# A change to a kernel

A Trainium2 kernel in raw Bass. Each change is traced through the code before it is run; then its result is given, and at the end why.

## The inputs

From the reference program:

~~~python
D_MODEL = 1024
BATCH = 1
SEQ = 256
DEPTH = 1
GRID_W = 64
CTX_LEN = 256
N_MIXERS = 4
N_MOD = 6
EPS = 1e-6
FFN_HIDDEN = -(-8 * D_MODEL // (3 * 256)) * 256
GLA_HEADS = 4
GLA_QK = D_MODEL // 2
GLA_VD = D_MODEL
GLA_DK = GLA_QK // GLA_HEADS
GLA_DV = GLA_VD // GLA_HEADS
GLA_RANK = 16
GLA_GATE_NORM = 16.0
GLA_CHUNK = 64
GLA_IN = 2 * GLA_QK + GLA_VD + D_MODEL + 2 * GLA_RANK
HY_SHORT = 3
HY_BANDS = 16
HY_EMB = 1 + 2 * HY_BANDS
HY_FILTER_DIM = 64
HY_DECAY_TARGET = 1e-2
HY_FAST_DECAY = 0.3
HY_SLOW_DECAY = 1.5
ML_HEADS = 4
ML_INNER = 2 * D_MODEL
ML_DH = ML_INNER // ML_HEADS
ML_BLOCK = 4
ML_NBLOCKS = ML_INNER // ML_BLOCK
ML_CONV = 3
ML_CHUNK = 64
S5_GROUP = 16
S5_GROUPS = D_MODEL // S5_GROUP
S5_STATE = 64
S5_DT_MIN = 1e-3
S5_DT_MAX = 1e-1
N_GLA = (DEPTH + 3) // N_MIXERS
N_HY = (DEPTH + 2) // N_MIXERS
N_ML = (DEPTH + 1) // N_MIXERS
N_S5 = DEPTH // N_MIXERS
DEPTH_2 = 2
HEAD_DIM = 64
ROPE_THETA = 10000.0
RMS_EPS = 1e-6
QBLK = 128
NEG_INF = -1e30
def setup_inputs(seed=0):
    out = dict(first_inputs(seed))
    for name, value in second_inputs(seed + 1).items():
        if name != "x":
            out[name + "_2"] = value
    return out
def setup_inputs(seed=0):
    import zlib
    import numpy as np
    out = dict(_drawn_inputs(seed))
    spreads = {}
    factors = {'gla_norm_g': 5.087, 'ev_q_norm_2': 7.09, 'ev_kv_norm_2': 3.753}
    for name, (base, spread) in spreads.items():
        noise = np.random.default_rng([zlib.crc32(name.encode()), seed]).standard_normal(out[name].shape)
        drawn = base * np.exp(spread * noise) if base else spread * noise
        out[name] = jnp.asarray(drawn.astype(out[name].dtype))
    for name, factor in factors.items():
        out[name] = (out[name] * factor).astype(out[name].dtype)
    return out
~~~

## The kernel

This version passes the check below. Parts that the changes do not touch are left out, as marked.

~~~python
from contextlib import ExitStack
import numpy as np
import concourse.bass as bass
from concourse import mybir
ACT = mybir.ActivationFunctionType
ALU = mybir.AluOpType
F32 = mybir.dt.float32
F32R = mybir.dt.float32r
BF16 = mybir.dt.bfloat16
U32 = mybir.dt.uint32
AX = mybir.AxisListType.X
P = 128
SEQ = 256
NT = SEQ // P
D = 1024
KD = D // P
# ... lines 17 to 21 left out
FF = 2816
FFC = FF // P
# ... lines 24 to 26 left out
NA_H, MLA_H, OD_H = 8, 8, 16
# ... lines 28 to 80 left out
def program(nc, a, out):
    with ExitStack() as ctx:
        def sb(name, shape, dt=F32):
            return ctx.enter_context(nc.sbuf_tensor(name, shape, dt))
        def sem(name):
            return ctx.enter_context(nc.semaphore(name))
        bank = [ctx.enter_context(nc.psum_tensor(f"bank{i}", [P, 512], F32)) for i in range(8)]
# ... lines 88 to 91 left out
        def over(name, where, at, words):
            return nc.alloc_sbuf_tensor_at(name, [P, words], F32R, offset=areas[where] + 4 * at)
        pool = area("weight_pool", POOL)
        work = area("work", 21504)
# ... lines 96 to 117 left out
        def view(t, at, *dims):
            n = 1
            for d in dims:
                n *= d
            v = t[:, at:at + n]
            if len(dims) == 2:
                return v.rearrange("p (a b) -> p a b", b=dims[1])
            if len(dims) == 3:
                return v.rearrange("p (a b c) -> p a b c", b=dims[1], c=dims[2])
            if len(dims) == 4:
                return v.rearrange("p (a b c d) -> p a b c d", b=dims[1], c=dims[2], d=dims[3])
            return v
        def dilated(v):
            return v.rearrange("p (a m s) -> p s m a", m=4, s=4)
        def by_sma(v):
            return v.rearrange("p (s m a) -> p s m a", m=4, s=4)
# ... lines 134 to 137 left out
        gla_high = [over(f"gla_w{j}_high", "weight_pool", 14336 + SLOT * j, SLOT) for j in range(2)]
        gla_low = [over(f"gla_slot{j}_low", "weight_pool", SLOT * j, SLOT) for j in range(SLOTS)]
        G1 = view(work, 0, 2, GH, 512)
        G2 = view(work, 4096, 2, GH, 512)
        qd = view(work, 8192, 2, GH, SEQ)
        kd = view(work, 10240, 2, GH, SEQ)
# ... lines 144 to 147 left out
        qT = view(work, 14336, GH, SEQ)
        vG = view(work, 15360, 4, GLA_V)
        rG = view(work, 19456, NT, D)
        keT = view(hTs, 0, 2, GH, 4, P)
        reset = work[:, 19200:21504]
# ... lines 153 to 159 stand in the diff
            return work[:, 4096 + at:4608 + at] if i < 4 else xn[:, 0, at:at + 512] if i < 8 else hTs[:, at:at + 512]
        def slice_bank(i, turned):
            return bank[(0 if 4 <= i < 8 else 4) + 2 * turned + i % 2]
        def slice_weights(i, k):
            if i == 10:
                return view(work, 16384, KD, 512)[:, k, :]
            return pv(L["mod", i, k // 4])[:, k % 4, :]
        hT = view(hTs, 0, KD, SEQ)
        normT = view(work, 16384, KD, SEQ)
        act_a = view(work, 16384, 2, 512)
        act_s = view(work, 19456, 2, 512)
# ... lines 171 to 179 stand in the diff
        odW = [[over(f"od_w{j}_{w}", where, at + 3072 * i, 3072) for i, w in enumerate(("high", "low"))]
               for j, (where, at) in enumerate((("weight_pool", 9216), ("work", 6656)))]
        evC = [[over(f"ev_c{i}_{w}", where, at + step * i, 1664) for w, where, at, step in (("high", "work", 8192, 2048), ("low", "weight_pool", 12288, 1664))]
# ... lines 183 to 185 left out
        evW = [[over(f"ev_w{i}_high", "work" if i < 5 else "normed", hi, SLOT), over(f"ev_w{i}_low", "weight_pool", lo, SLOT)] for i, (lo, hi) in enumerate(EV_CHUNKS)]
        nabias = view(work, 0, NA_H, NT, SEQ)
        qkN = view(work, 4096, 8, SEQ)
        vN = view(work, 6144, NT, NA_H * HD)
        vM = view(work, 7168, NT, MLA_H * HD)
        qM = view(work, 8192, MLA_H, SEQ)
        kM = view(work, 10240, MLA_H, SEQ)
# ... lines 193 to 207 left out
        odT = view(work, 12800, KD, SEQ)
        frow = consts[:, C_OM:C_OM + D]
        na_mask = view(consts, C_NM, NT, SEQ)
# ... lines 211 to 213 left out
        place = view(consts, C_PM, NT, SEQ)
        gmask = consts[:, C_GM:C_GM + 2 * P].bitcast(U32).rearrange("p (z i) -> p z i", z=2)
        names = """c_loaded vecs_loaded consts_loaded x_loaded ctx_loaded small_loaded gain_loaded gate_w_loaded table_copied bias_loaded final_loaded stored
            pool_zeroed zero_ready silc_zeroed dve_init vec_ps vec_cols silu_done mod_rows mod_loaded mod_copied mod_turned mod_cols eff_ready
# ... lines 218 to 224 stand in the diff
            mk_ps mk_out mv_ps mv_out mq_ps mq_rot mqT_ps mqT_out bias_ready
            s_ps max_ready prob_ready prob_scaled pT_ps pT_ready pv_ps o_out
            od_ps od_raw od_v rot_ready qkT_ps qkT_out out_ready
            w_used out_used act_chain dve_chain""".split()
        s = {n: sem(n) for n in names}
        class Load:
            pass
        loads, landed = [], {}
        def plan(key, at, parts, free, ring=None):
            e = Load()
            size = sum(int(np.prod(sh)) for _, sh, _ in parts)
# ... lines 236 to 245 stand in the diff
                    e.after[b.free[0]] = max(b.free[1], e.after.get(b.free[0], 0))
            loads.append(e)
            return e
        def pv(e, i=0):
            off, sh, _ = e.parts[i]
            return view(pool, e.at + off, *sh)
# ... lines 252 to 264 left out
        L = {}
# ... lines 266 to 273 left out
        def ring_weights(c):
# ... lines 275 to 277 left out
            if len(key) == 2:
                ring_chunk(key, (KD, 256), gin[:, :, col + 256 * i:col + 256 * i + 256], GLA_USED[c])
# ... lines 280 to 288 left out
        for i in (8, 9):
            for half in range(2):
                L["mod", i, half] = plan(f"mod{i}_{half}", 4096 * (i - 8) + 2048 * half,
                                         [(0, (4, 512), mod_v[:, 4 * half:4 * half + 4, i, :])], ("mod_rows", i + 1),
                                         ring=f"w_ring{2 * (i - 8) + half}")
# ... lines 294 to 299 stand in the diff
            if f == 2:
                for half in range(2):
                    L["mod", 11, half] = plan(f"mod11_{half}", 8192 + 2048 * half,
                                              [(0, (4, 512), mod_v[:, 4 * half:4 * half + 4, 11, :])], ("mod_rows", 12),
                                              ring=f"w_ring{(4, 0)[half]}")
            L["ffn"].append(plan(f"ffn{f % FF_RING}", FB * (f % FF_RING),
                                 [(0, (KD, P), fin[:, :, 0, f, :]), (1024, (KD, P), fin[:, :, 1, f, :]),
                                  (2048, (D,), fout[:, f, :])], ("loD_ready", f + 1), ring=f"w_ffn{f % FF_RING}"))
        L["c"] = plan("ev_c", 12288, [(0, (KD, 416), evin[:, :, 1536:1952])], ("c_ps", 2), ring="w_ring0")
        for i in range(4):
            L["qk", i] = plan(f"ev_qk{i}", (15616, 0, 2048, 4096)[i], [(0, (KD, 256), evin[:, :, 256 * i:256 * i + 256])], ("qk_ps", 2 * i + 2), ring=f"w_ring{i + 1}")
        L["va"] = plan("ev_v", 6144, [(0, (KD, 512), evin[:, :, 1024:1536])], ("vn_ps", 2), ring="w_ffn0")
        L["ukv"] = plan("ev_ukv", 10240, [(0, (1, 1024), ukv)], ("mv_ps", 2), ring="w_ffn1")
        L["uq"] = plan("ev_uq", 11264, [(0, (2, 768), uq)], ("mq_ps", 4), ring="w_ffn2")
# ... lines 314 to 357 left out
        U_OD = NA_H + MLA_H
        @block.sync
        def _(sp):
            def fetch(e):
                for name, value in e.after.items():
                    sp.wait_ge(s[name], value)
                for off, sh, src in e.parts:
                    sp.dma_start(view(pool, e.at + off, *sh), src).then_inc(e.sem, 16)
            def fetch_ring(bundles, ring, parts_of, first=0):
# ... lines 367 to 369 left out
                with sp.Fori(0, rounds - 1) as i:
                    for j in range(ring):
                        e = bundles[j]
                        sp.wait_ge(s[e.free[0]], i * ring + e.free[1])
                        for (off, sh, _), src in zip(e.parts, parts_of(i + 1, j)):
                            sp.dma_start(view(pool, e.at + off, *sh), src).then_inc(e.sem, 16)
# ... lines 376 to 391 left out
            sp.dma_start(view(work, 16384, KD, 512), mod_v[:, :, 10, :]).then_inc(s["mod_loaded"], 16)
# ... lines 393 to 409 left out
        def _(g):
# ... lines 411 to 421 left out
            def gate_rows(n):
                g.wait_ge(s["eff_ready"], 3 + 2 * n)
                g.dma_start(gates[n].rearrange("(k p) -> p k", p=P), eff[:, 3 + n, :], allow_slow_non_contiguous=True).then_inc(s["rows_out"], 16)
                g.wait_ge(s["rows_out"], 16 * n + 16)
                g.dma_start(rows[:, n, :], gates[n].partition_broadcast(P)).then_inc(s["rows_in"], 16)
            g.wait_ge(s["gain_loaded"], 16)
            g.wait_ge(s["silu_r"], 4)
            for t in range(NT):
# ... lines 430 to 435 stand in the diff
            gate_rows(1)
            g.wait_ge(s["w_used"], FFC)
            for t in range(NT):
# ... lines 439 to 448 left out
            g.wait_ge(s["o_out"], 8 + OD_PAIRS)
            g.dma_start(frow, a["norm_final_2"].partition_broadcast(P)).then_inc(s["final_loaded"], 16)
        @block.scalar
        def _(act):
# ... lines 453 to 469 left out
            def mod_copy(i):
# ... lines 471 to 473 left out
                act.activation(slice_rows(i), slice_bank(i, 0)[:, :], ACT.Copy).then_inc(s["mod_copied"], 1)
            def norm_stats(n, src, ready, count, before=None):
# ... lines 476 to 478 left out
                for t in range(NT):
# ... lines 480 to 482 left out
                    act.activation(stat[:, at + 2:at + 3], stat[:, at:at + 1], ACT.Sqrt, bias=eps, scale=1.0 / D).then_inc(s["std_ready"], 1)
# ... lines 484 to 497 left out
            def raw_square(n, t, count):
                act.wait_ge(s["res_ready"], count)
                at = NS + 6 * n + t
                act.activation(work[:, 20480:20480 + D], res[:, t, :], ACT.Square, accum_out=stat[:, at:at + 1]).then_inc(s["mean_ready"], 1)
# ... lines 502 to 509 left out
            def high(dst, e, off, landed_at, done):
                act.wait_ge(e.sem, landed_at)
                act.activation(dst[:, :], pool[:, e.at + off:e.at + off + dst.shape[1]], ACT.Copy).then_inc(s[done], 1)
# ... lines 513 to 520 left out
            def gla_split_high(c):
                e = L[GLA_CHUNKS[c]]
                act.wait_ge(e.sem, e.value)
                if c >= 2:
                    act.wait_ge(s[GLA_USED[c - 2][0]], GLA_USED[c - 2][1])
                act.activation(gla_high[c % 2][:, :], pool[:, e.at:e.at + SLOT], ACT.Copy).then_inc(s["gla_hi"], 1)
# ... lines 527 to 576 left out
                   .then_inc(s["silu_r"], 1)
            for zh in range(1, 8, 2):
                act.wait_ge(s["keT_ps"], zh + 1)
# ... lines 580 to 585 stand in the diff
            for t in range(NT):
                act.wait_ge(s["o_sum"], 2 * t + 2)
                act.activation(stat[:, 24 + 4 * t:28 + 4 * t], stat[:, 16 + 4 * t:20 + 4 * t], ACT.Sqrt, bias=eps, scale=1.0 / GDV)\
# ... lines 589 to 601 stand in the diff
            high(ffD[0][0], ffn[0], 2048, ffn[0].value, "hiD_ready")
            def y_stats(n, t):
                act.wait_ge(*((s["y_half"], n + 1) if t == 0 else y_done(n)))
                for b in (2 * t, 2 * t + 1):
                    act.activation(work[:, 20480 + 512 * (b % 2):20992 + 512 * (b % 2)], bank[b][:, :], ACT.Square,
                                   accum_out=stat[:, 32 + b:33 + b]).then_inc(s["y_square"], 1)
                act.wait_ge(s["y_square"], 4 * n + 2 * t + 2)
                chain(act.activation(stat[:, 36 + t:37 + t], stat[:, 33 + 2 * t:34 + 2 * t], ACT.Identity, bias=eps, scale=1.0 / D))
                act.activation(stat[:, 38 + t:39 + t], stat[:, 32 + 2 * t:33 + 2 * t], ACT.Sqrt, bias=stat[:, 36 + t:37 + t], scale=1.0 / D)\
                   .then_inc(s["y_std"], 1)
# ... lines 612 to 619 left out
            act.wait_ge(s["out_used"], 2)
            high(ffU[1][0], ffn[1], 0, ffn[1].value, "hiU_ready")
            def ffn_step(f, j, n_up, n_down, landed_at):
                act.wait_ge(s["ff_ps"], f + 1)
# ... lines 624 to 626 left out
                if n_up:
                    e = ffn[(j + 2) % FF_RING]
                    high(ffU[j % 2][0], e, 0, landed_at + STEP_F * ((j + 2) // FF_RING), "hiU_ready")
                if n_down:
# ... lines 631 to 633 left out
                    high(ffD[(j + 1) % 2][0], e, 2048, landed_at + STEP_F * ((j + 1) // FF_RING), "hiD_ready")
            STEP_F = 16 * 3
            for f in range(FF_RING):
                ffn_step(f, f, True, True, STEP_F)
            with act.Fori(0, FF_LOOPS - 1) as i:
                for j in range(FF_RING):
# ... lines 640 to 649 stand in the diff
                y_stats(1, t)
            raw_square(3, 0, 3)
            raw_high(3, lambda k: vecB[:, VB_MIX + k:VB_MIX + k + 1])
            raw_square(3, 1, 4)
            act.activation(stat[:, NS + 20:NS + 22], stat[:, NS + 18:NS + 20], ACT.Sqrt, bias=eps, scale=1.0 / D).then_inc(s["std_ready"], 1)
            def ev_high(i):
# ... lines 656 to 658 left out
                high(evW[i][0], e, SLOT * max(i - 4, 0), e.value, "ev_hi")
# ... lines 660 to 681 left out
            for t in range(NT):
                act.wait_ge(s["mv_ps"], t + 1)
                act.activation(vM[:, t, :], bank[2 + t][:, :], ACT.Copy).then_inc(s["mv_out"], 1)
            act.activation(stat[:, 92:93], eps, ACT.Exp)
            def exp_unit(u, j, halves, scale, col):
# ... lines 687 to 694 left out
                ins.then_inc(s["prob_ready"], 1)
            def turned_unit(u, j, free):
# ... lines 697 to 699 left out
                act.activation(probT[:, j % 2, :], bank[5 + j % 2][:, :], ACT.Copy).then_inc(s["pT_ready"], 1)
            def ev_exp(u):
# ... lines 702 to 709 left out
                ins.then_inc(s["prob_ready"], 1)
            def ev_turned(u):
# ... lines 712 to 714 left out
                act.activation(evT[:, u % 4, :], bank[5 + u % 2][:, :], ACT.Copy).then_inc(s["pT_ready"], 1)
            for q in range(U_OD // 2 + 1):
# ... lines 717 to 721 left out
                if q == 0:
                    act.wait_ge(s["vn_ps"], 2)
                    act.activation(vN[:, 1, :], bank[7][:, :], ACT.Copy, scale=stat[:, NS + 23:NS + 24]).then_inc(s["vn_act"], 1)
# ... lines 725 to 729 left out
            act.wait_ge(s["o_out"], 8)
# ... lines 731 to 734 left out
            def mlp(l):
                first, per = L["mlp", l], 16 * 2
                def step(r, j, n_up, n_down):
                    st = r * MLP_RING + (FFC + 16 * l + j)
                    act.wait_ge(s["ff_ps"], st + 1)
# ... lines 740 to 762 left out
            act.activation(stat[:, NS + 32:NS + 34], stat[:, NS + 30:NS + 32], ACT.Sqrt, bias=eps, scale=1.0 / D).then_inc(s["std_ready"], 1)
            def od_values(m, par, g, t):
# ... lines 765 to 769 left out
                act.activation(raw[:, t, :], bank[t][:, 0:256], ACT.Copy, scale=stat[:, 93 + t:94 + t]).then_inc(s["od_raw"], 1)
                act.activation(vO[:, par, g, t, :], bank[t][:, 256:384], ACT.Copy, scale=stat[:, 93 + t:94 + t]).then_inc(s["od_v"], 1)
            def od_turned(m, par, g):
                act.wait_ge(s["qkT_ps"], 3 * m + (g + 1))
                act.activation(qkT[:, par, g, :], bank[2][:, :], ACT.Copy).then_inc(s["qkT_out"], 1)
            def od_col(par, j):
                return lambda _: rsum[:, 32 + 4 * par + j:33 + 4 * par + j]
            def od_pair(m, n, pm, pn):
                u = None if n is None else 4 * n + U_OD
                if m is not None:
                    od_high(m, pm, 1, ("w_used", FFC + 16) if isinstance(m, int) and m == 0 else ("od_ps", 6 * m))
                    if n is None:
                        act.activation(stat[:, 92:93], eps, ACT.Exp)
                        act.wait_ge(s["place_ps"], 1)
                        act.activation(stat[:, 93:95], bank[3][:, 0:2], ACT.Copy).then_inc(s["place_ready"], 1)
# ... lines 785 to 828 left out
        def _(dve):
# ... lines 830 to 868 left out
            def low(dst, whole, high, done):
                dve.tensor_tensor(dst, whole, high.bitcast(F32), ALU.subtract).then_inc(s[done], 1)
# ... lines 871 to 938 left out
            def gate_to_ends(z):
# ... lines 940 to 942 left out
                dve.tensor_tensor(G1[:, z, :, 0:256], ends[:, :, whole:whole + 1].to_broadcast([P, GH, 256]),
                                  G2[:, z, :, 0:256], ALU.subtract).then_inc(s["d_ready"], 1)
                dve.tensor_tensor(lat_chunks(G1[:, z]), ends[:, :, 4:8].unsqueeze(3).to_broadcast([P, GH, 4, CHUNK]),
                                  lat_chunks(G2[:, z]), ALU.subtract).then_inc(s["d_ready"], 1)
# ... lines 947 to 1004 left out
            for z in range(2):
                for u in range(2):
                    dve.wait_ge(s["sT_ps"], 2 * z + u + 1)
# ... lines 1008 to 1014 left out
            for j in range(4):
                for z in range(2):
                    dve.wait_ge(s["upd_ps"], 2 * j + z + 1)
# ... lines 1018 to 1045 left out
                                                   in0=bank[2 * t + h // 2][:, GDV * (h % 2):GDV * (h % 2) + GDV],
                                                   scalar=stat[:, 8 + 4 * t + h:9 + 4 * t + h],
                                                   in1=rG[:, t, GDV * h:GDV * h + GDV], op0=ALU.mult, op1=ALU.mult)
                ins.then_inc(s["og_ready"], 1)
# ... lines 1050 to 1062 stand in the diff
            def gated(n, t):
                if t == 0:
                    dve.wait_ge(s["rows_in"], 16 * n + 16)
                for h in range(2):
                    dve.wait_ge(s["y_square"], 4 * n + 2 * t + h + 1)
                    dve.tensor_tensor(xn[:, t, 512 * h:512 * h + 512], bank[2 * t + h][:, :], rows[:, n, 512 * h:512 * h + 512], ALU.mult)\
                       .then_inc(s["y_gated"], 1)
            def gated_update(n, t):
                dve.wait_ge(s["y_std"], 2 * n + t + 1)
                chain(dve.reciprocal(stat[:, 86 + t:87 + t], stat[:, 38 + t:39 + t]))
                dve.wait_ge(s["y_gated"], 4 * n + 2 * t + 2)
                dve.scalar_tensor_tensor(out=res[:, t, :], in0=xn[:, t, :], scalar=stat[:, 86 + t:87 + t], in1=res[:, t, :],
                                         op0=ALU.mult, op1=ALU.add).then_inc(s["res_ready"], 1)
                dve.wait_ge(s["res_ready"], 2 * n + t + 1)
# ... lines 1077 to 1105 left out
                chain.enter(i, 2 * FF_RING)
                for j in range(FF_RING):
                    ffn_step(i * FF_RING + (FF_RING + j), j, True, True)
# ... lines 1109 to 1116 stand in the diff
                    dve.wait_ge(s["hT_hi"], RAW_HI[n] + i + 1)
                    for k in (2 * b, 2 * b + 1):
                        src = turned_bank(n, b)[:, 256 * (k - 2 * b):256 * (k - 2 * b) + 256]
                        ins = dve.scalar_tensor_tensor(out=hT2[1][:, k, :], in0=src, scalar=gain(k),
                                                       in1=hT2[0][:, k, :].bitcast(F32), op0=ALU.mult, op1=ALU.subtract)
# ... lines 1122 to 1181 left out
            for t in range(NT):
                for hf in range(2):
# ... lines 1184 to 1186 left out
                    dst = qtm[:, t, 4 * hf:4 * hf + 4, :]
                    dve.tensor_copy(dst[:, :, 0:NOPE], src[:, :, 0:NOPE]).then_inc(s["mq_rot"], 1)
                    rotate(dst[:, :, NOPE:MQ], src[:, :, NOPE:MQ], mrope[:, t], 4, ROPE, rt, lambda ins: ins.then_inc(s["mq_rot"], 1))
# ... lines 1190 to 1197 left out
            def neg_max(u, j, src, halves, scale, addend):
                dve.wait_ge(s["s_ps"], u + 1)
                v = bank[3 + j % 2][:, :].rearrange("p (a k) -> p a k", a=halves)
                dst = stat[:, 48 + 2 * (j % 4):48 + 2 * (j % 4) + halves]
                if addend is not None:
                    if not isinstance(u, int) or u >= 2:
                        dve.wait_ge(s["prob_ready"], u - 1)
                    sc = score[:, j % 2, :].rearrange("p (a k) -> p a k", a=halves)
                    chain(dve.scalar_tensor_tensor(out=sc, in0=v, scalar=scale, in1=addend, op0=ALU.mult, op1=ALU.add))
                    dve.tensor_reduce(dst, sc, AX, ALU.max, negate=True).then_inc(s["max_ready"], 1)
                else:
                    chain(dve.tensor_reduce(dst, v, AX, ALU.max, negate=True))
                    dve.tensor_scalar(dst, dst, scale, None, ALU.mult).then_inc(s["max_ready"], 1)
            def ev_max(u):
                dve.wait_ge(s["s_ps"], u + 1)
                v = bank[EV_SCORE[u % 4]][:, :].rearrange("p (a k) -> p a k", a=2)
                dst = stat[:, 48 + 2 * (u % 4):50 + 2 * (u % 4)]
                if u < MLA_H:
                    chain(dve.tensor_reduce(dst, v, AX, ALU.max, negate=True))
                    dve.tensor_scalar(dst, dst, MQ ** -0.5, None, ALU.mult).then_inc(s["max_ready"], 1)
                    return
                dve.wait_ge(s["bias_ready"], NA_H)
                dve.wait_ge(s["prob_ready"], u - 1)
                sc = score[:, u % 2, :].rearrange("p (a k) -> p a k", a=2)
                chain(dve.scalar_tensor_tensor(out=sc, in0=v, scalar=HD ** -0.5, in1=nabias[:, u - MLA_H], op0=ALU.mult, op1=ALU.add))
                dve.tensor_reduce(dst, sc, AX, ALU.max, negate=True).then_inc(s["max_ready"], 1)
            def ev_scale(u):
                dve.wait_ge(s["prob_ready"], u + 1)
# ... lines 1226 to 1230 left out
            def ev_out(p):
                dve.wait_ge(s["pv_ps"], p + 1)
                dve.tensor_copy(oT[:, (p + 4) % 8, :], bank[EV_OUT[p % 2]][:, 0:SEQ]).then_inc(s["o_out"], 1)
# ... lines 1234 to 1249 left out
            def update(n, t):
                dve.wait_ge(*((s["y_half"], n + 1) if t == 0 else y_done(n)))
# ... lines 1252 to 1259 left out
                ins.then_inc(s["res_ready"], 1)
                dve.wait_ge(s["res_ready"], 2 * n + t + 1)
# ... lines 1262 to 1308 left out
            def od_scale(u, par, j):
                dve.wait_ge(s["prob_ready"], u + 1)
# ... lines 1311 to 1314 left out
            def od_out(n):
                dve.wait_ge(s["pv_ps"], 2 * n + (PV0 + 2))
                dve.tensor_copy(dilated(odT[:, n, :]), by_sma(bank[7][:, 0:SEQ])).then_inc(s["o_out"], 1)
# ... lines 1318 to 1360 left out
        def _(pe):
            mm = pe.matmul
            def landed_wait(e):
                pe.wait_ge(e.sem, e.value)
# ... lines 1365 to 1378 left out
            def turn_raw(n, order=None):
                for t in range(NT):
                    pe.wait_ge(s["res_ready"], 2 * (n - 2) + t + 1)
# ... lines 1382 to 1391 left out
            def mod_slice(i):
                if i >= 2:
                    pe.wait_ge(s["mod_copied"], i - 1)
                for k in range(KD):
                    if i == 10:
                        pe.wait_ge(s["mod_loaded"], 16)
                    elif k % 4 == 0:
                        landed_wait(L["mod", i, k // 4])
# ... lines 1400 to 1433 left out
            for zh in range(8):
                if zh >= 4:
                    pe.wait_ge(s["gate_in"], zh - 3)
                mm(bank[zh % 4][:, :], wgate[:, P * zh:P * zh + P], glrT, start=True, stop=True).then_inc(s["gate_ps"], 1)
# ... lines 1438 to 1442 left out
            def gla_part(w, j, k0, kn, tokens, weights):
                for k in range(k0, k0 + kn):
                    pair = [x[:, k, tokens] for x in gla_tokens], [x[:, k - k0, weights] for x in w]
# ... lines 1446 to 1490 left out
            for z in range(2):
                for u in range(2):
# ... lines 1493 to 1497 left out
                    ins.then_inc(s["sT_ps"], 1)
# ... lines 1499 to 1510 left out
            def context_state(z):
# ... lines 1512 to 1515 left out
                ins.then_inc(s["upd_ps"], 1)
            def state_updates(j):
                pe.wait_ge(s["state_ready"], 2 * j)
                for h in range(GH):
                    for z in range(2):
# ... lines 1521 to 1524 left out
                        if h == GH - 1:
                            ins.then_inc(s["upd_ps"], 1)
# ... lines 1527 to 1536 left out
            def in_chunk(h, banks):
                for b in banks:
                    for z in range(2):
                        ins = mm(bank[b][:, GDV * h:GDV * h + GDV], sT[:, z, b % 2, 2 * h + b // 2, :],
                                 vG[:, 2 + b // 2, GDV * (2 * (b % 2) + h):GDV * (2 * (b % 2) + h) + GDV], start=(h == 0 and z == 0), stop=False,
                                 skip_group_check=True)
# ... lines 1543 to 1556 left out
            def turn_mixed(n, src, ready=None):
                for t in range(NT):
                    if ready:
                        pe.wait_ge(s[ready], t + 1)
                    for b in range(4):
                        for k in (2 * b, 2 * b + 1):
                            ins = pe.transpose(bank[4 + b][:, 256 * (k - 2 * b) + P * t:256 * (k - 2 * b) + P * t + P],
# ... lines 1564 to 1601 stand in the diff
            mod_turn(11)
            pe.wait_ge(s["mod_cols"], 12)
            turn_tokens(2, xn)
            def zero_banks():
# ... lines 1606 to 1618 stand in the diff
                    pe.wait_ge(s["ff_mid"], f - 1)
                for g in range(2):
                    for n, k in enumerate(K_ORDER):
                        if n % 2 == 0 and g == 0:
                            pe.wait_ge(s["hT_lo"], n // 2 + 1)
                        ins = split_mm(bank[4 + j % 2][:, 256 * g:256 * g + 256],
                                       both(ffU[j % 2], lambda x: x[:, 1024 * g + P * k:1024 * g + P * k + P]),
                                       both(hT2, lambda x: x[:, k, :]), n == 0, n == KD - 1)
                ins.then_inc(s["ff_ps"], 1)
            def ffn_down(f, j, last=False):
                pe.wait_ge(s["ff_mid"], f + 1)
                pe.wait_ge(s["loD_ready"], f + 1)
                for b in range(4):
                    ins = split_mm(bank[b][:, :], both(mid2, lambda x: x[:, j % 2, P * (b // 2):P * (b // 2) + P]),
                                   both(ffD[j % 2], lambda x: x[:, 512 * (b % 2):512 * (b % 2) + 512]), False, last, running=True)
                    if last and b == 1:
                        ins.then_inc(s["y_half"], 1)
# ... lines 1636 to 1697 left out
            def latent_keys():
                pe.wait_ge(s["cT_dve"], 1)
                pe.wait_ge(s["qk_dve"], 4)
                landed_wait(L["ukv"])
# ... lines 1702 to 1705 left out
            def latent_queries():
                landed_wait(L["uq"])
# ... lines 1708 to 1725 left out
            def latent_values():
                pe.wait_ge(s["mk_out"], MLA_H)
                for t in range(NT):
                    mm(bank[2 + t][:, :], cT[:, 2, P * t:P * t + P], wk[:, :, NOPE:], start=True, stop=True).then_inc(s["mv_ps"], 1)
# ... lines 1730 to 1743 left out
            def ev_scores(p):
                if p >= 2:
                    pe.wait_ge(s["prob_ready"], 2 * p - 2)
# ... lines 1747 to 1764 left out
            def ev_attend(p):
                pe.wait_ge(s["pT_ready"], 2 * p + 2)
                if p >= 2:
                    pe.wait_ge(s["o_out"], p - 1)
# ... lines 1769 to 1782 left out
            def ev_out(t, k0, kn):
                for k in range(k0, k0 + kn):
                    e = L["eo", k // 4]
                    landed_wait(e)
                    pe.wait_ge(s["o_out"], (k + 4) % 8 + 1)
# ... lines 1788 to 1791 left out
            for q in range(1, U_OD // 2 + 1):
# ... lines 1793 to 1795 left out
                if q == U_OD // 2 - 1:
                    pe.wait_ge(s["prob_ready"], U_OD - 2)
# ... lines 1798 to 1810 left out
            pe.wait_ge(s["o_out"], 7)
            ev_out(1, 4, 4).then_inc(s["out_used"], 1)
            ev_out(0, 2, 2).then_inc(s["y_half"], 1)
            ev_out(1, 0, 4).then_inc(s["out_used"], 1)
            def mlp(l):
                def up(st, j):
# ... lines 1817 to 1825 left out
                    ins.then_inc(s["ff_ps"], 1)
                def down(st, j, last=False):
                    pe.wait_ge(s["ff_mid"], st + 1)
                    pe.wait_ge(s["loD_ready"], st + 1)
                    for t in range(NT):
# ... lines 1831 to 1834 left out
                        if last and t == 0:
                            ins.then_inc(s["y_half"], 1)
# ... lines 1837 to 1878 left out
            def od_scores(u, par, t):
                pe.wait_ge(s["prob_ready"], u)
# ... lines 1881 to 1893 left out
            def od_attend(u, par, t, n):
                pe.wait_ge(s["pT_ready"], u + 2)
                if t == 0:
                    pe.wait_ge(s["o_out"], n + 8)
# ... lines 1898 to 1903 left out
            def od_out(t, k0, kn):
                for k in range(k0, k0 + kn):
                    e = L["oo", k // 4]
                    if t == 0 and k % 4 == 0:
                        landed_wait(e)
                    pe.wait_ge(s["o_out"], 8 + k + 1)
# ... lines 1910 to 1913 left out
            def od_last(n, pn):
# ... lines 1915 to 1932 left out
                pe.wait_ge(s["pT_ready"], U_OD + 4 * OD_PAIRS)
                od_out(1, 0, 4).then_inc(s["out_used"], 1)
                od_out(0, 7, 1).then_inc(s["y_half"], 1)
                od_out(1, 4, 4).then_inc(s["out_used"], 1)
# ... lines 1937 to 1999 left out
~~~

## The check

Each version is built for the chip and then run in the instruction-level simulator with its race detector on. The run must end, and the outputs must be finite and agree with the reference within bounds. A version can fail by a data race, a semaphore race, a deadlock, NaN or inf, wrong values, a read of memory that it has not written, or a refusal by the build. The simulator fills memory that was never written with NaN and refuses most reads of bytes that still belong to an earlier tile.

## Change 1, to the kernel above

~~~diff
--- before.py
+++ after.py
@@ -153,7 +153,10 @@
         states = view(work, 4096, 2, 2, GH, GDV)
         og = view(work, 0, NT, D)
         oT = view(hTs, 2048, KD, SEQ)
-        ogT = view(work, 2048, KD, SEQ)
+        ogT2 = [view(over(f"mixed_{w}", "work", at, 2048), 0, KD, SEQ) for w, at in (("high", 8192), ("low", 12288))]
+        GO_HIGH = [("weight_pool", 16384), ("weight_pool", 17408), ("work", 10240), ("work", 11264), ("work", 14336), ("hT", 1024), ("hT", 2048), ("hT", 3072)]
+        goH = [over(f"gla_out{k}_high", where, at, D) for k, (where, at) in enumerate(GO_HIGH)]
+        goL = [over(f"gla_out{k}_low", "weight_pool", 8192 + D * k, D) for k in range(KD)]
         rows = view(work, 6144, 2, D)
         def slice_rows(i):
             at = 512 * (i % 2)
@@ -171,9 +174,9 @@
         hT2 = [view(over(f"hT_{w}", "hT", 2048 * i, 2048), 0, KD, SEQ) for i, w in enumerate(("high", "low"))]
         mid2 = [view(over(f"hidden_{w}", "work", 17408 + 1024 * i, 1024), 0, 2, 512) for i, w in enumerate(("high", "low"))]
         ffU = [[over(f"ffn_up{j}_{w}", "work", at + 2048 * i, 2048) for i, w in enumerate(("high", "low"))]
-               for j, at in enumerate((10240, 0))]
+               for j, at in enumerate((0, 10240))]
         ffD = [[over(f"ffn_down{j}_{w}", "work", at + 4096 + 1024 * i, 1024) for i, w in enumerate(("high", "low"))]
-               for j, at in enumerate((10240, 0))]
+               for j, at in enumerate((0, 10240))]
         mlU = [[over(f"mlp_up{j}_{w}", "work", 8192 * j + 2048 * i, 2048) for i, w in enumerate(("high", "low"))] for j in range(2)]
         mlD = [[over(f"mlp_down{j}_{w}", "work", 8192 * j + 4096 + 2048 * i, 2048) for i, w in enumerate(("high", "low"))]
                for j in range(2)]
@@ -218,7 +221,7 @@
             std_ready mean_ready root_ready row_ps row_out ev_hi ev_lo place_ps place_ready xn_ready xT_ps hT_act hT_dve
             glr_ps glr_ready gate_ps gate_in gate_ln gate_sum exp_b decay_ready d_ready exp_d kd_ready ke_ready
             gla_hT_hi gla_hT_lo gla_hi gla_lo half_used proj_ps proj_out silu_r gr_ready keT_ps keT_act keT_dve sT_ps sT_ready upd_ps state_ready inter_ps o_ps o_sq o_sum o_std og_ready
-            ogT_ps ogT_act ogT_dve rows_out rows_in y_half y_square y_gated y_std res_ready
+            go_hi go_lo go_lo_dve ogT_ps ogT_hi ogT_lo rows_out rows_in y_half y_square y_gated y_std res_ready
             hiU_ready loU_ready hiD_ready loD_ready od_hi od_lo hT_hi hT_lo
             ff_ps ff_act ff_mid
             c_ps c_std c_ready cT_ps cT_act cT_dve kpe_ready qk_ps qk_dve vn_ps vn_act vn_dve
@@ -236,10 +239,11 @@
             assert at + size <= POOL, key
             e.at, e.size, e.parts, e.free = at, size, parts, free
             name = ring or f"w_{key}"
-            if name not in landed:
-                landed[name] = [sem(name), 0]
-            landed[name][1] += 16 * len(parts)
-            e.sem, e.value = landed[name][0], landed[name][1]
+            if parts[0][2] is not None:
+                if name not in landed:
+                    landed[name] = [sem(name), 0]
+                landed[name][1] += 16 * len(parts)
+                e.sem, e.value = landed[name][0], landed[name][1]
             e.after = {}
             for b in loads:
                 if b.at < at + size and at < b.at + b.size:
@@ -294,6 +298,7 @@
         plan("gla_split", 10240, [(0, (8192,), None)], ("proj_ps", 20))
         for i in range(2):
             L["go", i] = plan(f"gla_out{i}", [8192, 12288][i], [(0, (4, D), gout[:, 4 * i:4 * i + 4, :])], ("out_used", i + 1))
+        plan("gla_out_high", 16384, [(0, (2048,), None)], ("out_used", 2))
         FB = 3072
         L["ffn"] = []
         for f in range(FFC):
@@ -430,6 +435,11 @@
                 for h in range(GH):
                     v = rG[:, t, GDV * h:GDV * h + GDV]
                     g.tensor_tensor(v, v, gnrow[:, :], ALU.mult).then_inc(s["gr_ready"], 1)
+            for k in range(6):
+                g.wait_ge(s["go_hi"], k + 1)
+                e = L["go", k // 4]
+                g.tensor_tensor(goL[k][:, :], pool[:, e.at + D * (k % 4):e.at + D * (k % 4) + D], goH[k][:, :].bitcast(F32), ALU.subtract)\
+                 .then_inc(s["go_lo"], 1)
             g.wait_ge(s["table_copied"], 16)
             g.wait_ge(s["o_ps"], 1)
             gate_rows(0)
@@ -580,6 +590,14 @@
                 act.activation(keT[:, zh // GH, zh % GH], bank[zh % 4][:, :].rearrange("p (t d) -> p t d", t=4), ACT.Copy)\
                    .then_inc(s["keT_act"], 1)
             act.activation(stat[:, 92:93], eps, ACT.Sqrt)
+            def gla_out_high(k):
+                high(goH[k], L["go", k // 4], D * (k % 4), L["go", k // 4].value, "go_hi")
+            act.wait_ge(s["sT_ps"], 4)
+            for k in range(5):
+                gla_out_high(k)
+            act.wait_ge(s["upd_ps"], 8)
+            for k in range(5, KD):
+                gla_out_high(k)
             act.wait_ge(s["o_ps"], 1)
             for b in range(4):
                 act.activation(work[:, 12288 + 512 * b:12800 + 512 * b], bank[b][:, :], ACT.Square).then_inc(s["o_sq"], 1)
@@ -589,13 +607,9 @@
                    .then_inc(s["o_std"], 1)
             mod_copy(8)
             mod_copy(9)
-            def turn_evac(n, dst, order):
-                for b in (0, 2):
-                    act.wait_ge(s["ogT_ps"], 4 * n + b + 1)
-                    for k in (2 * b, 2 * b + 1):
-                        ins = act.activation(order(dst[:, k, :]), by_sma(bank[4 + b][:, 256 * (k - 2 * b):256 * (k - 2 * b) + 256]), ACT.Copy)
-                    ins.then_inc(s["ogT_act"], 1)
-            turn_evac(0, ogT, by_sma)
+            for b in range(4):
+                act.wait_ge(s["ogT_ps"], b + 1)
+                act.activation(ogT2[0][:, 2 * b:2 * b + 2, :], bank[4 + b][:, :].rearrange("p (k t) -> p k t", k=2), ACT.Copy).then_inc(s["ogT_hi"], 1)
             ffn = L["ffn"]
             act.wait_ge(s["og_ready"], 2)
             high(ffU[0][0], ffn[0], 0, ffn[0].value, "hiU_ready")
@@ -640,10 +654,10 @@
                     ffn_step(i * FF_RING + (FF_RING + j), j, True, True, i * STEP_F + 2 * STEP_F)
             for f in range(FF_LOOPS * FF_RING, FFC):
                 ffn_step(f, f % FF_RING, f + 2 < FFC, f + 1 < FFC, (FF_LOOPS + 1) * STEP_F)
-                if f >= FFC - 3 and f < FFC - 1:
-                    half = f - (FFC - 3)
+                if f == FFC - 3 or f == FFC - 1:
+                    half = (f - (FFC - 3)) // 2
                     if half:
-                        act.wait_ge(s["ff_ps"], FFC - 1)
+                        act.wait_ge(s["ff_ps"], FFC)
                     high(evC[half][0], L["c"], 1664 * half, L["c"].value, "ev_hi")
             act.activation(stat[:, 92:93], eps, ACT.Sqrt)
             for t in range(NT):
@@ -1050,13 +1064,13 @@
             mod_reduce(8)
             mod_reduce(9)
             dve.wait_ge(s["mod_cols"], 10)
-            def turn_evac(n, dst, order):
-                for b in (1, 3):
-                    dve.wait_ge(s["ogT_ps"], 4 * n + b + 1)
-                    for k in (2 * b, 2 * b + 1):
-                        ins = dve.tensor_copy(order(dst[:, k, :]), by_sma(bank[4 + b][:, 256 * (k - 2 * b):256 * (k - 2 * b) + 256]))
-                    ins.then_inc(s["ogT_dve"], 1)
-            turn_evac(0, ogT, by_sma)
+            for k in (6, 7):
+                dve.wait_ge(s["go_hi"], k + 1)
+                e = L["go", 1]
+                low(goL[k][:, :], pool[:, e.at + D * (k - 4):e.at + D * (k - 4) + D], goH[k][:, :], "go_lo_dve")
+            for b in range(4):
+                dve.wait_ge(s["ogT_hi"], b + 1)
+                low(ogT2[1][:, 2 * b:2 * b + 2, :], bank[4 + b][:, :].rearrange("p (k t) -> p k t", k=2), ogT2[0][:, 2 * b:2 * b + 2, :], "ogT_lo")
             ffn = L["ffn"]
             low_weights(ffU[0], ffn[0], 0, "hiU_ready", 1, "loU_ready")
             low_weights(ffD[0], ffn[0], 2048, "hiD_ready", 1, "loD_ready")
@@ -1109,8 +1123,8 @@
             chain.leave(FF_LOOPS - 1)
             for f in range(FF_LOOPS * FF_RING, FFC):
                 ffn_step(f, f % FF_RING, f + 2 < FFC, f + 1 < FFC)
-                if f >= FFC - 3 and f < FFC - 1:
-                    half = f - (FFC - 3)
+                if f == FFC - 3 or f == FFC - 1:
+                    half = (f - (FFC - 3)) // 2
                     low_weights(evC[half], L["c"], 1664 * half, "ev_hi", half + 1, "ev_lo")
             def raw_low(n, gain):
                 for i, b in enumerate(RAW_ORDER):
@@ -1564,38 +1578,36 @@
                                                src[:, t, P * k:P * k + P], ident)
                         if t == NT - 1:
                             ins.then_inc(s["ogT_ps"], 1)
-            def out_product(n, keys, srcT, order=(0, 1)):
-                def part(e, i, b, kk):
-                    k = 4 * order[i] + kk
-                    return mm(bank[b][:, :], srcT[:, k, P * (b // 2):P * (b // 2) + P], pv(e)[:, kk, 512 * (b % 2):512 * (b % 2) + 512],
-                              start=(i == 0 and kk == 0), stop=(i == 1 and kk == 3))
-                if n:
-                    pe.wait_ge(s["prob_ready"], U_OD)
-                    pe.wait_ge(s["o_out"], 7)
-                else:
-                    pe.wait_ge(s["ogT_act"], 2)
-                    pe.wait_ge(s["ogT_dve"], 2)
-                e = L[keys[order[0]]]
-                landed_wait(e)
-                for kk in range(4):
-                    for b in range(4):
-                        ins = part(e, 0, b, kk)
-                ins.then_inc(s["out_used"], 1)
-                e = L[keys[order[1]]]
-                landed_wait(e)
-                if n:
-                    pe.wait_ge(s["o_out"], 8)
-                for b in range(4):
-                    for kk in range(4):
-                        ins = part(e, 1, b, kk)
-                    if b == 1:
-                        ins.then_inc(s["y_half"], 1)
-                ins.then_inc(s["out_used"], 1)
+            def split_mm(out_, left, right, start, stop, running=False):
+                flag = {"skip_group_check": True} if running or not (start or stop) else {}
+                mm(out_, left[0], right[0], start=start, stop=False, **flag)
+                mm(out_, left[0], right[1], start=False, stop=False, **flag)
+                return mm(out_, left[1], right[0], start=False, stop=stop, **flag)
+            def both(pair, pick):
+                return [pick(x) for x in pair]
             mod_turn(8)
             mod_turn(9)
             pe.wait_ge(s["mod_cols"], 10)
             turn_mixed(0, og, "og_ready")
-            out_product(0, [("go", 0), ("go", 1)], ogT)
+            def out_part(k, b):
+                t, h = b // 2, b % 2
+                return split_mm(bank[b][:, :], both(ogT2, lambda x: x[:, k, P * t:P * t + P]),
+                                both((goH[k], goL[k]), lambda x: x[:, 512 * h:512 * h + 512]), k == 0, k == KD - 1)
+            for k in range(4):
+                pe.wait_ge(s["ogT_lo"], k // 2 + 1)
+                pe.wait_ge(s["go_lo"], k + 1)
+                for b in range(4):
+                    ins = out_part(k, b)
+            ins.then_inc(s["out_used"], 1)
+            pe.wait_ge(s["ogT_lo"], 4)
+            pe.wait_ge(s["go_lo"], 6)
+            pe.wait_ge(s["go_lo_dve"], 2)
+            for b in range(4):
+                for k in range(4, KD):
+                    ins = out_part(k, b)
+                if b == 1:
+                    ins.then_inc(s["y_half"], 1)
+            ins.then_inc(s["out_used"], 1)
             mod_slice(10)
             mod_slice(11)
             mod_turn(10)
@@ -1606,13 +1618,6 @@
                 for b in range(4):
                     mm(bank[b][:, :], zero[:, 0:P], zero[:, :], start=True, stop=False, skip_group_check=True)
             zero_banks()
-            def split_mm(out_, left, right, start, stop, running=False):
-                flag = {"skip_group_check": True} if running or not (start or stop) else {}
-                mm(out_, left[0], right[0], start=start, stop=False, **flag)
-                mm(out_, left[0], right[1], start=False, stop=False, **flag)
-                return mm(out_, left[1], right[0], start=False, stop=stop, **flag)
-            def both(pair, pick):
-                return [pick(x) for x in pair]
             def ffn_up(f, j):
                 pe.wait_ge(s["loU_ready"], f + 1)
                 if not isinstance(f, int) or f >= 2:
~~~

### Trace

1. Hunks in order.
 - Views: `ogT` goes. `ogT2` is at work 8192 and 12288 (2048 words each). `goH` holds eight 1024-word tiles: pool 16384 and 17408, work 10240, 11264 and 14336, hT 1024, 2048 and 3072. `goL[k]` is at pool 8192+1024k.
 - `ffU`/`ffD` swap bases: j=0 at work 0, j=1 at work 10240.
 - Semaphores: `go_hi go_lo go_lo_dve ogT_hi ogT_lo` replace `ogT_act ogT_dve`.
 - `plan`: a semaphore is made only if the part has a source. A new reservation covers pool 16384..18432 until `out_used` 2.
 - GpSimd: six subtractions into goL[0..5].
 - ACT: eight high copies, four bank copies, and evC half 1 moved to f=21.
 - DVE: lows of goL[6,7], four lows of ogT2, and evC half 1 moved.
 - PE: `out_product` becomes three-term `out_part`; `split_mm` and `both` move up.

2. Are pool 16384..18432 free when ACT writes goH[0], goH[1]? `gla_high[1]` ends there, since `gla_split` covers 10240..18432 until `proj_ps` 20. ACT has `act.wait_ge(s["sT_ps"], 4)`. The sT products come after the projections in PE's program, and the Trainium skill says matmuls start and complete in program order. The lows read from gla_high precede the projections that used them. Later loads there inherit `("out_used", 2)` from the reservation. Closed.

3. goH[2,3] cover 10240..12288, exactly `kd` (2*4*256=2048). The scores are the printed role of kd, and `sT_ps` counts 2*z+u+1 up to 4, so all are done. goH[4] covers 14336..15360, exactly `qT`, the source from which qd is made before sT. ACT has also passed `keT_ps` 8 by then, from zh=7. Some producers and readers are in omitted lines; nothing printed reads either buffer after sT.

4. goH[5..7] cover hT 1024..4096, inside `keT` (2*4*4*128=4096 words). Readers are context_state and state_updates. ACT waits `upd_ps` 8; DVE's loop waits 2*j+z+1, whose last value is 8, so eight is the full consumed count. Does slice 8 or 9 collide? `slice_rows` gives `hTs[:, at:at+512]` with at 0 or 512, so it ends at 1024, below goH[5]. Closed.

5. goL aliases the raw go weights: L["go",0] at 8192 and L["go",1] at 12288 with D*(k%4) give 8192+1024k. The subtraction is in place with identical addresses and order. For k=0, GpSimd waits `go_hi` 1, set after ACT read raw 0 and wrote goH[0]. For k=5 it waits 6. DVE does k=6,7 at pool 12288+1024*(k-4), waiting 7 and 8. ACT waits `e.sem` at `e.value` for the DMA landing, which carries over to the others. All operands are SBUF, legal for GpSimd, and elements stay in their own partitions. Each semaphore has one incrementing engine, so no wait can be met by another's increment.

6. Can ACT now stall for ever on the go loads? It needs them before `o_sq`, earlier than before. Go 0 waits `proj_ps` 20 and older pool frees, which precede sT. The sync order at lines 376 to 390 is left out; a load held by `og_ready` ahead of the go fetch would make a cycle. The plan order puts go before the ffn loads, and the printed work-16384 load stands at line 391. No printed line makes the cycle. GpSimd waits `go_hi` 6, then `o_ps` and gate_rows(0); ACT needs no GpSimd result newer than gr_ready in that stretch. PE's upd 8 rests on DVE state work and keT copies already issued. No cycle is visible.

7. Mixed transpose. `turn_mixed` raises `ogT_ps` once per bank at t=1. ACT copies bank 4+b as [P,2,256]; transposes wrote 256*(k-2b)+128*t, so token order matches, and the removed by_sma was on both sides. DVE then reads the same bank only after `ogT_hi` b+1, so ACT and DVE never share a bank: ACT may be on 5 while DVE is on 4. PE meanwhile writes banks 0..3. VectorE takes one PSUM input plus one SBUF input, legal. ogT2 high covers qd, dead after o; low covers 12288..14336, the Square scratch, whose o_sum read is earlier and complete because ACT waited `o_sum` before og could exist.

8. Product. For k=0 on bank 0: wait ogT_lo 1, go_lo 1; the first matmul has start=True, the other two start=False. k=0..3 runs over four banks, then `out_used` 1. Then ogT_lo 4, go_lo 6, go_lo_dve 2; k=4..7 per bank, stop at k=7, `y_half` after bank 1, `out_used` 2. Each bank holds only one open group, so no `first_mm` clears another's bits. goH has the needed high for each k, since each go_lo implies its go_hi. The old values of banks 0..3 were consumed before `og_ready`, which turn_mixed waits. Increments number the same as before. Afterwards mod_slice(10) writes bank 4; ogT_lo 4 already covers its ACT and DVE readers.

9. The swap: does ffU[0][0] at 0..2048 overwrite og while PE transposes it? `act.wait_ge(s["og_ready"], 2)` alone would not protect it, but ACT's preceding loop waited `ogT_ps` 4, meaning all transposes completed. Low 2048..4096 follows via hiU_ready. ffD[0] at 4096..6144 replaces states, read before o; `rows` starts at 6144. ffU[1][0] at 10240 covers goH[2,3] and waits `out_used` 2; its low at 12288 covers ogT2 low and waits the high. ffD[1] at 14336 covers goH[4] and follows `ff_ps` 1. hT2 over goH[5..7] is written after turn_tokens, which PE issues after the product. Closed.

10. evC[1] high is at 10240..11904, now under ffU[1]. FFC=22; the last user is f=21, odd. ACT writes it at f=21 after `ff_ps` 22, and (21-19)//2=1 gives half 1. Half 0 at f=19 targets 8192..9856, ogT2 high, long dead. DVE uses the same indices. At f=20 neither engine does a half, and no later PE step before ev_lo needs it, so no stall.

11. `plan`: gla_split no longer has e.sem; it and gla_out_high are not put in L, so no printed line fetches them. e.at, e.size and e.free are still set. The pool end 18432 was already asserted by gla_split. `split_mm` is defined before out_part. Whether omitted lines still name `turn_evac` or `ogT_act` cannot be seen; nothing printed does.

12. Forecast: no fault found. The riskiest access is ffU[0][0] over og, closed by ACT's `act.wait_ge(s["ogT_ps"], b + 1)` at b=3. The residue is the unseen sync order and the exact layout of ke. A pass is expected.

Verdict before the run: it passes the check (chance of passing: 79 in 100).

### Result

The version passed the check. It also gave the right result on a Trainium2 chip.

## Why change 1 passed

A near version read memory that it had not written, or went out of bounds:

~~~text
RuntimeError: Attempt to read data for sbuf tensor mixed_low_59 (id: 35) accessed memory that's potentially conflicting with
  - ffn_up0_low_81 (line 93, 
~~~

From that version to this one:

~~~diff
--- before.py
+++ after.py
@@ -154,5 +154,5 @@
         og = view(work, 0, NT, D)
         oT = view(hTs, 2048, KD, SEQ)
-        ogT2 = [view(over(f"mixed_{w}", "work", at, 2048), 0, KD, SEQ) for w, at in (("high", 2048), ("low", 12288))]
+        ogT2 = [view(over(f"mixed_{w}", "work", at, 2048), 0, KD, SEQ) for w, at in (("high", 8192), ("low", 12288))]
         GO_HIGH = [("weight_pool", 16384), ("weight_pool", 17408), ("work", 10240), ("work", 11264), ("work", 14336), ("hT", 1024), ("hT", 2048), ("hT", 3072)]
         goH = [over(f"gla_out{k}_high", where, at, D) for k, (where, at) in enumerate(GO_HIGH)]
@@ -175,7 +175,7 @@
         mid2 = [view(over(f"hidden_{w}", "work", 17408 + 1024 * i, 1024), 0, 2, 512) for i, w in enumerate(("high", "low"))]
         ffU = [[over(f"ffn_up{j}_{w}", "work", at + 2048 * i, 2048) for i, w in enumerate(("high", "low"))]
-               for j, at in enumerate((10240, 0))]
+               for j, at in enumerate((0, 10240))]
         ffD = [[over(f"ffn_down{j}_{w}", "work", at + 4096 + 1024 * i, 1024) for i, w in enumerate(("high", "low"))]
-               for j, at in enumerate((10240, 0))]
+               for j, at in enumerate((0, 10240))]
         mlU = [[over(f"mlp_up{j}_{w}", "work", 8192 * j + 2048 * i, 2048) for i, w in enumerate(("high", "low"))] for j in range(2)]
         mlD = [[over(f"mlp_down{j}_{w}", "work", 8192 * j + 4096 + 2048 * i, 2048) for i, w in enumerate(("high", "low"))]
@@ -655,8 +655,8 @@
             for f in range(FF_LOOPS * FF_RING, FFC):
                 ffn_step(f, f % FF_RING, f + 2 < FFC, f + 1 < FFC, (FF_LOOPS + 1) * STEP_F)
-                if f >= FFC - 3 and f < FFC - 1:
-                    half = f - (FFC - 3)
+                if f == FFC - 3 or f == FFC - 1:
+                    half = (f - (FFC - 3)) // 2
                     if half:
-                        act.wait_ge(s["ff_ps"], FFC - 1)
+                        act.wait_ge(s["ff_ps"], FFC)
                     high(evC[half][0], L["c"], 1664 * half, L["c"].value, "ev_hi")
             act.activation(stat[:, 92:93], eps, ACT.Sqrt)
@@ -1124,6 +1124,6 @@
             for f in range(FF_LOOPS * FF_RING, FFC):
                 ffn_step(f, f % FF_RING, f + 2 < FFC, f + 1 < FFC)
-                if f >= FFC - 3 and f < FFC - 1:
-                    half = f - (FFC - 3)
+                if f == FFC - 3 or f == FFC - 1:
+                    half = (f - (FFC - 3)) // 2
                     low_weights(evC[half], L["c"], 1664 * half, "ev_hi", half + 1, "ev_lo")
             def raw_low(n, gain):
~~~

The weak place is the first FFN weight pair. ACT writes `ffU[0][0]` after `act.wait_ge(s["og_ready"], 2)`, and DVE then calls `low_weights(ffU[0], ffn[0], 0, "hiU_ready", 1, "loU_ready")`. No printed wait in either asks for `out_used`, so both may run while PE is still in `out_part`.

In the near version `enumerate((10240, 0))` put `ffn_up0_low` at work 12288 to 14336, exactly `mixed_low`. The message reports a read of `mixed_low` conflicting with `ffn_up0_low`. The only printed reader of `mixed_low` is PE's `both(ogT2, ...)` in `out_part`. `ffn_up0_high` at 10240 also lay on `goH[2]` and `goH[3]`.

Here `enumerate((0, 10240))` puts the first pair at 0 to 4096. Its first 2048 words are `og`, whose transposes have finished once ACT's loop has passed `act.wait_ge(s["ogT_ps"], b + 1)` with b=3. `mixed_high` had to leave 2048 for 8192, since the low half now takes 2048 to 4096. The pair at 10240 is now `ffU[1]`, guarded by `act.wait_ge(s["out_used"], 2)`.

The rule comes from the message and the code: a range may be reused only after its last reader.

The trace in hindsight. The forecast was right. Step 9 decided it: `ogT_ps` 4 frees `og`, and "waits `out_used` 2" protects 10240 to 14336. Two statements were wrong, without effect on the verdict. Step 6 gives "lines 376 to 390" as the omitted span and puts the load "at line 391"; the omitted span is 376 to 391, so the load is the line after. Step 3 calls the scores "the printed role of `kd`", but the matmuls of the sT loop are in omitted lines, and of `kd` only the view and a semaphore name are printed. Step 6's freedom from a cycle rested on that omitted sync order, steps 2 and 3 partly on omitted producers and readers, and step 11 on unseen uses of removed names. The pass settles these for the simulator, and the right result on the chip agrees.

To carry over. When operands are placed over work space that the next stage prefetches into, compute each prefetch buffer's word range and check that its first write waits for the last reader of what lies there. Swapping double buffers also changes which wait guards each range.
